# Second-half FFN norm by token columns and a diagonal spread, an in-place final scale with the last multiply split over Vector and Pool, and a reordered start-up

A Trainium2 kernel in raw Bass, reviewed for correctness before it was run.

## The reference

~~~python
import jax, jax.numpy as jnp
from jax import lax
import numpy as np
D_MODEL = 1024
BATCH = 1
SEQ = 1024
DEPTH = 1
CHUNK = 64
PLE_DIM = 256
EPS = 1e-6
LRU_WIDTH = D_MODEL // 2
LRU_BLOCKS = 8
LRU_BLOCK = LRU_WIDTH // LRU_BLOCKS
CONV_WIDTH = 4
LRU_C = 8.0
N_Q_HEADS = 8
N_KV_HEADS = 2
HEAD_DIM = 64
Q_GROUP = N_Q_HEADS // N_KV_HEADS
WINDOW = 128
WINDOW_CHUNKS = WINDOW // CHUNK
ATTN_WIDTH = N_Q_HEADS * HEAD_DIM
KV_WIDTH = N_KV_HEADS * HEAD_DIM
MIX_WIDTH = LRU_WIDTH + ATTN_WIDTH
IN_WIDTH = 2 * LRU_WIDTH + ATTN_WIDTH + 2 * KV_WIDTH
D_FF = 4 * D_MODEL
NEG_INF = -1e30
kernel_name = "hymba_rglru_swa_sink_alibi_block"
def rmsnorm(x, g):
    xf = x.astype(jnp.float32)
    y = xf * lax.rsqrt(jnp.mean(xf * xf, axis=-1, keepdims=True) + EPS)
    return (y * g.astype(jnp.float32)).astype(x.dtype)
def causal_depthwise_conv(x, w, b):
    s = x.shape[1]
    xp = jnp.pad(x, ((0, 0), (CONV_WIDTH - 1, 0), (0, 0)))
    out = b
    for k in range(CONV_WIDTH):
        out = out + xp[:, k:k + s] * w[k]
    return out
def _lin_rec_combine(e1, e2):
    a1, b1 = e1
    a2, b2 = e2
    return a1 * a2, a2 * b1 + b2
def rg_lru(x, w_a, b_a, w_i, b_i, lam):
    bsz, s, _ = x.shape
    xb = x.reshape(bsz, s, LRU_BLOCKS, LRU_BLOCK)
    r = jax.nn.sigmoid((jnp.einsum('bsnc,ncd->bsnd', xb, w_a).reshape(bsz, s, LRU_WIDTH) + b_a).astype(jnp.float32))
    ig = jax.nn.sigmoid((jnp.einsum('bsnc,ncd->bsnd', xb, w_i).reshape(bsz, s, LRU_WIDTH) + b_i).astype(jnp.float32))
    log_a = LRU_C * r * jax.nn.log_sigmoid(lam.astype(jnp.float32))
    a = jnp.exp(log_a)
    mult = jnp.sqrt(-jnp.expm1(2.0 * log_a))
    bterm = mult * (ig * x.astype(jnp.float32))
    _, h = lax.associative_scan(_lin_rec_combine, (a, bterm), axis=1)
    return h.astype(x.dtype)
def alibi_slopes(n_heads):
    return jnp.power(2.0, -8.0 * jnp.arange(1, n_heads + 1, dtype=jnp.float32) / n_heads)
def chunk_window_attention(q, k, v, sinks):
    bsz, s = q.shape[:2]
    nc = s // CHUNK
    pad = (WINDOW_CHUNKS - 1) * CHUNK
    kw = WINDOW_CHUNKS * CHUNK
    qc = q.reshape(bsz, nc, CHUNK, N_KV_HEADS, Q_GROUP, HEAD_DIM)
    kp = jnp.pad(k, ((0, 0), (pad, 0), (0, 0), (0, 0))).reshape(bsz, nc + WINDOW_CHUNKS - 1, CHUNK, N_KV_HEADS, HEAD_DIM)
    vp = jnp.pad(v, ((0, 0), (pad, 0), (0, 0), (0, 0))).reshape(bsz, nc + WINDOW_CHUNKS - 1, CHUNK, N_KV_HEADS, HEAD_DIM)
    kb = jnp.concatenate([kp[:, w:w + nc] for w in range(WINDOW_CHUNKS)], axis=2)
    vb = jnp.concatenate([vp[:, w:w + nc] for w in range(WINDOW_CHUNKS)], axis=2)
    scores = jnp.einsum('bcqhgd,bckhd->bhgcqk', qc, kb,
                        preferred_element_type=jnp.float32) * (HEAD_DIM ** -0.5)
    qi = jnp.arange(CHUNK)
    kj = jnp.arange(kw)
    dist = jnp.abs(pad + qi[:, None] - kj[None, :]).astype(jnp.float32)
    slopes = alibi_slopes(N_Q_HEADS).reshape(N_KV_HEADS, Q_GROUP)
    bias = -slopes[:, :, None, None, None] * dist[None, None, None]
    key_pos = jnp.arange(nc)[:, None] * CHUNK - pad + kj[None, :]
    valid = (key_pos >= 0)[None, None, None, :, None, :]
    scores = jnp.where(valid, scores + bias[None], NEG_INF)
    sink = jnp.broadcast_to(sinks.astype(jnp.float32).reshape(1, N_KV_HEADS, Q_GROUP, 1, 1, 1),
                            scores.shape[:-1] + (1,))
    probs = jax.nn.softmax(jnp.concatenate([scores, sink], axis=-1), axis=-1)[..., :kw]
    out = jnp.einsum('bhgcqk,bckhd->bcqhgd', probs.astype(v.dtype), vb)
    return out.reshape(bsz, s, ATTN_WIDTH)
def setup_inputs(seed: int = 0) -> dict:
    key = jax.random.key(seed)
    ks = jax.random.split(key, 24)
    f32 = jnp.float32
    def nrm(k, shape, scale):
        return jax.random.normal(k, shape, f32) * scale
    def gain(k, shape):
        return 1.0 + 0.05 * jax.random.normal(k, shape, f32)
    a0 = jax.random.uniform(ks[10], (DEPTH, LRU_WIDTH), f32, 0.9, 0.999)
    base = a0 ** (1.0 / LRU_C)
    lam = jnp.log(base) - jnp.log1p(-base)
    return {
        "x": nrm(ks[0], (BATCH, SEQ, D_MODEL), 1.0),
        "p": nrm(ks[1], (DEPTH, BATCH, SEQ, PLE_DIM), 1.0),
        "g_mix": gain(ks[2], (DEPTH, D_MODEL)),
        "w_in": nrm(ks[3], (DEPTH, D_MODEL, IN_WIDTH), D_MODEL ** -0.5),
        "w_conv": nrm(ks[4], (DEPTH, CONV_WIDTH, LRU_WIDTH), CONV_WIDTH ** -0.5),
        "b_conv": nrm(ks[5], (DEPTH, LRU_WIDTH), 0.02),
        "w_lru_a": nrm(ks[6], (DEPTH, LRU_BLOCKS, LRU_BLOCK, LRU_BLOCK), LRU_BLOCK ** -0.5),
        "b_lru_a": nrm(ks[7], (DEPTH, LRU_WIDTH), 0.02),
        "w_lru_i": nrm(ks[8], (DEPTH, LRU_BLOCKS, LRU_BLOCK, LRU_BLOCK), LRU_BLOCK ** -0.5),
        "b_lru_i": nrm(ks[9], (DEPTH, LRU_WIDTH), 0.02),
        "lru_lambda": lam,
        "sinks": nrm(ks[11], (DEPTH, N_Q_HEADS), 0.5),
        "g_lru_out": gain(ks[12], (DEPTH, LRU_WIDTH)),
        "g_attn_out": gain(ks[13], (DEPTH, ATTN_WIDTH)),
        "w_out": nrm(ks[14], (DEPTH, MIX_WIDTH, D_MODEL), MIX_WIDTH ** -0.5),
        "g_ffn": gain(ks[15], (DEPTH, D_MODEL)),
        "w_ff1": nrm(ks[16], (DEPTH, D_MODEL, D_FF), D_MODEL ** -0.5),
        "w_ff2": nrm(ks[17], (DEPTH, D_FF, D_MODEL), D_FF ** -0.5),
        "g_ple": gain(ks[18], (DEPTH, D_MODEL)),
        "w_ple_gate": nrm(ks[19], (DEPTH, D_MODEL, D_MODEL), D_MODEL ** -0.5),
        "w_ple_proj": nrm(ks[20], (DEPTH, PLE_DIM, D_MODEL), PLE_DIM ** -0.5),
        "g_final": gain(ks[21], (D_MODEL,)),
    }
def reference(x, p, g_mix, w_in, w_conv, b_conv, w_lru_a, b_lru_a, w_lru_i, b_lru_i,
              lru_lambda, sinks, g_lru_out, g_attn_out, w_out, g_ffn, w_ff1, w_ff2,
              g_ple, w_ple_gate, w_ple_proj, g_final):
    bsz, s, _ = x.shape
    o1 = LRU_WIDTH
    o2 = 2 * LRU_WIDTH
    o3 = o2 + ATTN_WIDTH
    o4 = o3 + KV_WIDTH
    for i in range(DEPTH):
        h = rmsnorm(x, g_mix[i])
        z = h @ w_in[i]
        lx, lg = z[..., :o1], z[..., o1:o2]
        q = z[..., o2:o3].reshape(bsz, s, N_Q_HEADS, HEAD_DIM)
        k = z[..., o3:o4].reshape(bsz, s, N_KV_HEADS, HEAD_DIM)
        v = z[..., o4:].reshape(bsz, s, N_KV_HEADS, HEAD_DIM)
        lx = causal_depthwise_conv(lx, w_conv[i], b_conv[i])
        y_lru = rg_lru(lx, w_lru_a[i], b_lru_a[i], w_lru_i[i], b_lru_i[i], lru_lambda[i])
        y_lru = rmsnorm(y_lru * jax.nn.gelu(lg), g_lru_out[i])
        y_att = rmsnorm(chunk_window_attention(q, k, v, sinks[i]), g_attn_out[i])
        x = x + jnp.concatenate([y_lru, y_att], axis=-1) @ w_out[i]
        h = rmsnorm(x, g_ffn[i])
        x = x + jnp.square(jax.nn.relu(h @ w_ff1[i])) @ w_ff2[i]
        gate = jax.nn.sigmoid(rmsnorm(x, g_ple[i]) @ w_ple_gate[i])
        x = x + gate * (p[i] @ w_ple_proj[i])
    return rmsnorm(x, g_final)
_drawn_inputs = setup_inputs
def setup_inputs(seed=0):
    import zlib
    import numpy as np
    out = dict(_drawn_inputs(seed))
    spreads = {}
    factors = {'b_lru_a': 21.369, 'b_lru_i': 8.0, 'g_ple': 25.929}
    for name, (base, spread) in spreads.items():
        noise = np.random.default_rng([zlib.crc32(name.encode()), seed]).standard_normal(out[name].shape)
        drawn = base * np.exp(spread * noise) if base else spread * noise
        out[name] = __import__('jax').numpy.asarray(drawn.astype(out[name].dtype))
    for name, factor in factors.items():
        out[name] = (out[name] * factor).astype(out[name].dtype)
    return out
~~~

## The kernel before

This version passed the check below.

Parts that the change does not touch are left out, as marked.

~~~python
from contextlib import ExitStack
import numpy as np
import concourse.bass as bass
from concourse import mybir
F32 = mybir.dt.float32
F32R = mybir.dt.float32r
ALU = mybir.AluOpType
ACT = mybir.ActivationFunctionType
AX = mybir.AxisListType
P = 128
SEQ = 1024
D = 1024
KD = D // P
HALF = SEQ // 2
LRU = D // 2
LT = LRU // P
ATT = D // 2
HD = 64
NQ, NKV = 8, 2
CHUNK = 64
KVW = NKV * HD
IN_W = 2 * LRU + ATT + 2 * KVW
FF = 4 * D
PLE = 256
EPS = 1e-6
NEG_INF = -1e30
UNITS = SEQ // (2 * CHUNK)
PAD = CHUNK
PIECE = 2048
HP = PIECE // 2
QP = HP // 2
STAGES = 4
IN_PIECES = IN_W // 256
OUT_PIECES = 4
FF_BLOCK = 256
FF_BLOCKS = FF // FF_BLOCK
GATE_PIECES = D // 256
PARTS = ((0, HALF), (HALF, HALF // 2), (HALF + HALF // 2, HALF // 2))
LAST = len(PARTS) - 1
FF_FIRST = IN_PIECES + OUT_PIECES
GATE_FIRST = FF_FIRST + 2
IN_GROUPS = 4 * IN_PIECES
L_GROUPS = 16
A_GROUPS = 16
L0 = IN_GROUPS
A0 = L0 + L_GROUPS
MAIN_GROUPS = A0 + A_GROUPS
IN_BANKS = 4
OUT_BANKS = 3
A_BANKS = (1, 2, 0, 3)
FIRST_FF = (1, 2, 0, 3)
GATE_AT = [7, 10, 13, 16]
H_MIX, H_LRU, H_ATT, H_PLE = 0, 16, 24, 32
SS_MIX, SS_LRU, SS_ATT, SS_FFN, SS_PLE, SS_FIN = 0, 2, 4, 6, 8, 10
SQ_TILES = [8, 8, 4, 4, 4, 4, 8, 8, 8, 8] + [12, 4, 4]
SQ_BY = [sum(SQ_TILES[:n + 1]) for n in range(len(SQ_TILES))]
RING = 2
GATE_TOKENS = (PARTS[0], (HALF, HALF), PARTS[1], PARTS[2])
CELLS = [(m, t) for t in (0, 1) for m in range(4)] + [(m, 0) for m in range(4, KD)] + [
    (m, t) for t in (2, 3) for m in range(4, KD)]
LATE_CELLS = [c for c in CELLS if c[1] > 0]
GATE_BANKS = (0, 1, 5, 6)
SP_STORES, ACT_STORES = (slice(0, 2), slice(4, 6)), (slice(2, 4), slice(6, 8))
POOL_OUT, DVE_OUT = (6, 7), range(6)
LAST_HALVES = PARTS[LAST][1] // P
FIN_BANKS = (4, 5)
RING_FREE = 2
SPLIT_SUMS = (SS_MIX, SS_MIX + 1, SS_ATT, SS_ATT + 1, SS_FFN, SS_PLE, SS_PLE + 1)
PRODUCTS = 7
WARM, WARM_END = 9, 7
VEC = {}
for _name, _n in (("g_mix", KD), ("w_conv", 4 * LT), ("b_conv", LT), ("b_lru_a", LT), ("b_lru_i", LT),
                  ("lru_lambda", LT), ("g_lru_out", LT), ("g_attn_out", LT), ("g_ffn", KD), ("g_ple", KD),
                  ("g_final", KD), ("sinks", 8)):
    VEC[_name] = slice(sum(v.stop - v.start for v in VEC.values()), sum(v.stop - v.start for v in VEC.values()) + _n)
NVEC = sum(v.stop - v.start for v in VEC.values())
def build(nc, x, p, vectors, gates_w, w_in, w_out, w_ff1, w_ff2, w_ple_gate, w_ple_proj, alibi, out):
    ctx = ExitStack()
    with ctx:
        KB = 1024
# ... lines 81 to 83 left out
        def sem(name):
            return ctx.enter_context(nc.semaphore(name))
        XT, HH, HL, WH, WL, ST = 0, 32 * KB, 64 * KB, 96 * KB, 112 * KB, 128 * KB
        T, Y, G, Q = 144 * KB, 160 * KB, 176 * KB, 192 * KB
        KV = 208 * KB
# ... lines 89 to 161 left out
        bank = [ctx.enter_context(nc.psum_tensor(f"bank{i}", [P, HALF], F32)) for i in range(8)]
# ... lines 163 to 191 left out
            sem(n) for n in ("att_normed", "ffn_scaled", "ffn_high", "ffn_ready"))
        w1_in, w1_high, w1_split, s_made, w2_in, w2_high, w2_split, prod_done = (
            sem(n) for n in ("w1_in", "w1_high", "w1_split", "s_made", "w2_in", "w2_high", "w2_split", "prod_done"))
        p1_read, p5_read, u2_made, u3_made, c22_made, c12_made, c11_read, c21_made = (
            sem(n) for n in ("p1_read", "p5_read", "u2_made", "u3_made", "c22_made", "c12_made", "c11_read",
                             "c21_made"))
        t_made, t_high, t_ready = ({i: sem(f"{n}{i}") for i in (1, 2, 3, 4)} for n in ("t_made", "t_high", "t_ready"))
        u_scaled = sem("u_scaled")
        fin_diagonal, fin_spread, fin_kept = (sem(n) for n in ("fin_diagonal", "fin_spread", "fin_kept"))
        relu_done, u_sq, u_ready, y_added, pp_ready, gate_scaled, x_gated, fin_ready = (
            sem(n) for n in ("relu_done", "u_sq", "u_ready", "y_added", "pp_ready", "gate_scaled", "x_gated",
                             "fin_ready"))
        def half(hf):
            return slice(hf * HALF, (hf + 1) * HALF)
        def w1_quarter(ring, q):
            return ring[:, FF_FIRST % 2, :].rearrange("p (k m c) -> p k m c", k=KD, m=2)[
                :, LT * (q // 2):LT * (q // 2 + 1), q % 2, :]
        def left(i, w, c):
            return (w1_quarter(w, 0), c[:, 1], c[:, 0], w1_quarter(w, 1), c[:, 2], w1_quarter(w, 2),
# ... lines 211 to 263 left out
        def piece_free(eng, n):
# ... lines 265 to 270 left out
            else:
                eng.wait_ge(main_done, A0 + 12 + 4 * (n - IN_PIECES - 2))
        def tokens(part):
            return slice(PARTS[part][0], sum(PARTS[part]))
        def span(n):
            return (half(n % 2), HALF) if n < SS_FIN else (tokens(n - SS_FIN), PARTS[n - SS_FIN][1])
        def ring_tile(ring, q):
            return ring[:, q % RING, :] if q < SQ_BY[SS_FIN] else ring[:, q % RING, 0:PARTS[LAST][1]]
        def result(k, part):
            return xT[:, k, tokens(part)]
        def cell(q):
            m, t = CELLS[q]
            first, width = GATE_TOKENS[t]
            return m, t, slice(first, first + width), width
        def scaled(k):
            width = PARTS[LAST][1]
            if k in POOL_OUT:
                return xT[:, k, tokens(LAST)]
            return bank[(7, 0, 1)[k // 2]][:, k % 2 * width:(k % 2 + 1) * width]
        def fin_column(c):
            return lam[:, 3, c:c + 1]
        def fin_diag(c):
            first = tokens(LAST).start + c * P
            return r_fin[:, first:first + P]
        def cell_square(q):
            return sq2[:, (SQ_BY[SS_FIN - 1] + q) % RING, 0:cell(q)[3]]
        def add_square(eng, n, i, ring, total):
            q = SQ_BY[n] - SQ_TILES[n] + i
            if n >= 2 and i == 0:
                eng.wait_ge(ss_done, n - 1)
            eng.wait_ge(sq_done, q + 1)
            if q >= 1:
                eng.wait_ge(sq_used, q)
            dst, src = total[:, span(n)[0]], ring_tile(ring, q)
            if i == 0:
                eng.tensor_copy(dst, src).then_inc(sq_used, 1)
            else:
                eng.tensor_tensor(dst, dst, src, ALU.add).then_inc(sq_used, 1)
        block = ctx.enter_context(nc.Block())
        @block.sync
        def _(sp):
            def load_x(i):
                hf, k = i // 4, 2 * (i % 4)
                sp.dma_start(xT[:, k:k + 2, half(hf)], x.rearrange("(k p) t -> p k t", p=P)[:, k:k + 2, half(hf)]
                             ).then_inc(x_in[i], 16)
            def load_half(s, src):
                if s >= STAGES:
                    sp.wait_ge(w_split, s - STAGES + 1)
                sp.dma_start(stage[:, s % STAGES, :], src).then_inc(stage_in[s % STAGES], 16)
            def load_piece(n, w, i):
                for h in range(2):
                    load_half(2 * n + h, w[i, h])
            sp.dma_start(stage[:, 0, 0:QP], w_in[0, 0, :, 0:QP]).then_inc(first_w_in, 16)
            sp.dma_start(xT[:, 1, half(0)], x[P:2 * P, half(0)]).then_inc(x_in[0], 16)
            sp.dma_start(stage[:, 0, QP:HP], w_in[0, 0, :, QP:HP]).then_inc(stage_in[0], 16)
            for k in (2, 3):
                sp.dma_start(xT[:, k, half(0)], x[k * P:(k + 1) * P, half(0)]).then_inc(
                    x_in[1] if k == 2 else third_x_in, 16)
            for s in range(1, 4):
                if s > 1:
                    load_x(s)
                load_half(s, w_in[place(s)])
            for i in range(4, 8):
                load_x(i)
            for n in range(2, IN_PIECES):
                load_piece(n, w_in, n)
                if n == 2:
                    sp.dma_start(gate_w[:, :, :, :], gates_w).then_inc(gatew_in, 16)
            load_piece(IN_PIECES, w_out, 0)
            sp.wait_ge(y_normed, LT)
            sp.dma_start(bias[:, :], alibi).then_inc(bias_in, 16)
            for i in range(1, OUT_PIECES):
                load_piece(IN_PIECES + i, w_out, i)
            load_piece(FF_FIRST, w_ff1, 0)
            load_piece(FF_FIRST + 1, w_ff2, 0)
            def load_w1(b):
                for h in range(2):
                    sp.dma_start(w_raw[:, FF_FIRST % 2, h * HP:(h + 1) * HP], w_ff1[b, h]).then_inc(w1_in, 16)
            def load_w2(b):
                sp.wait_ge(ff2_done, 16 * b)
                for h in range(2):
                    sp.dma_start(w_raw[:, (FF_FIRST + 1) % 2, h * HP:(h + 1) * HP], w_ff2[b, h]).then_inc(w2_in, 16)
            sp.wait_ge(ff1_done, 4)
            load_w1(1)
            load_w2(1)
            with sp.Fori(2, FF_BLOCKS) as b:
                sp.wait_ge(prod_done, PRODUCTS * b - PRODUCTS)
                load_w1(b)
                load_w2(b)
            sp.wait_ge(prod_done, PRODUCTS * (FF_BLOCKS - 2) + 3)
            sp.dma_start(pT[:, :, :], p.rearrange("(k q) t -> q k t", q=P)).then_inc(p_in, 16)
            for h in range(2):
                sp.dma_start(pw_raw[:, h * HP:(h + 1) * HP], w_ple_proj[0, h]).then_inc(pw_in, 16)
            sp.wait_ge(prod_done, PRODUCTS * (FF_BLOCKS - 2) + 5)
            for i in range(GATE_PIECES):
                load_half(2 * (GATE_FIRST + i), w_ple_gate[i, 0])
                if i == 0:
                    sp.wait_ge(u_scaled, 4 * (FF_BLOCKS - 1))
                load_half(2 * (GATE_FIRST + i) + 1, w_ple_gate[i, 1])
            out_tiles = out.rearrange("(k p) t -> p k t", p=P)
            for part in range(LAST):
                for pair in range(KD // 2):
                    k = 2 * pair
                    sp.wait_ge(out_ready[k], part + 1)
                    sp.wait_ge(out_ready[k + 1], part + 1)
                    sp.dma_start(out_tiles[:, k:k + 2, tokens(part)], result(slice(k, k + 2), part)
                                 ).then_inc(out_done[pair], 16)
            for run in SP_STORES:
                for k in range(run.start, run.stop):
                    sp.wait_ge(out_ready[k], LAST + 1)
                sp.dma_start(out_tiles[:, run, tokens(LAST)], result(run, LAST)).then_inc(last_done, 16)
            for pair in range(KD // 2):
                sp.wait_ge(out_done[pair], 16 * LAST)
            sp.wait_ge(last_done, 16 * (len(SP_STORES) + len(ACT_STORES)))
        @block.gpsimd
        def _(pool):
# ... lines 387 to 471 left out
            def final_add(q):
                m, t, tok, _ = cell(q)
                if m == 0:
                    pool.wait_ge(ss_done, SS_PLE + t + 1)
                pool.wait_ge(sq_done, SQ_BY[SS_FIN - 1] + q + 1)
                pool.wait_ge(sq_used, SQ_BY[SS_FIN - 1] + q)
                dst = acc2[:, tok]
                if m == 0:
                    pool.tensor_copy(dst, cell_square(q)).then_inc(sq_used, 1)
                else:
                    pool.tensor_tensor(dst, dst, cell_square(q), ALU.add).then_inc(sq_used, 1)
            for q in range(len(CELLS) - 2):
                final_add(q)
            pool.wait_ge(x_scaled, KD)
            pool.wait_ge(fin_kept, 1)
            for k in POOL_OUT:
                pool.tensor_tensor(result(k, LAST), xT[:, k, tokens(LAST)], r_fin[:, tokens(LAST)], ALU.mult
                                   ).then_inc(out_ready[k], 1)
        @block.tensor
        def _(pe):
            def passes(o, whi, wlo, hh, hl, first, last, onto=False):
                pe.matmul(o, whi, hh, start=first, stop=False, skip_group_check=onto)
                pe.matmul(o, whi, hl, start=False, stop=False, skip_group_check=onto)
                return pe.matmul(o, wlo, hh, start=False, stop=last, skip_group_check=onto)
            def group(g, n, kt, m, hf, k_h, h_first, ready, middle=None):
                cols = PIECE // kt
                o, before = main_bank(g)
# ... lines 499 to 515 left out
            def first_half():
                pe.wait_ge(first_high, 1)
                pe.wait_ge(h_high, H_MIX + 1)
                for m in range(2):
                    pe.matmul(bank[m][:, :], w_hi[:, 0, m * P:(m + 1) * P], h_hi[:, 0, half(0)], start=True,
                              stop=False)
                pe.wait_ge(first_low, 1)
                for m in range(2):
                    pe.matmul(bank[m][:, :], w_lo[:, 0, m * P:(m + 1) * P], h_hi[:, 0, half(0)], start=False,
                              stop=False)
                pe.wait_ge(h_ready, H_MIX + 1)
                for m in range(2):
                    pe.matmul(bank[m][:, :], w_hi[:, 0, m * P:(m + 1) * P], h_lo[:, 0, half(0)], start=False,
                              stop=False)
                for s in range(4):
# ... lines 531 to 533 left out
                    for k in range(4 * h + (s == 0), 4 * h + 4):
                        if s == 0 and k == 2:
                            pe.wait_ge(w_split, 1)
                        if n == 0:
                            pe.wait_ge(h_ready, H_MIX + k + 1)
                        for m in range(2):
                            c = k * 256 + m * P
                            last = passes(bank[2 * n + m][:, :], w_hi[:, n, c:c + P], w_lo[:, n, c:c + P],
                                          h_hi[:, k, half(0)], h_lo[:, k, half(0)], k == 0, k == KD - 1)
                            if k == KD - 1:
                                last.then_inc(main_done, 1)
            def sum_rows(n, total, b):
                if n >= 1:
                    pe.wait_ge(rms_done, n)
                tok, width = span(n)
                if n in SPLIT_SUMS:
# ... lines 550 to 700 left out
            pe.sem_inc(y_added, 4)
            pe.wait_ge(rms_done, SS_ATT + 2)
            pe.wait_ge(w_split, 2 * (FF_FIRST + 1))
            for hf in range(2):
# ... lines 705 to 707 left out
                for k, m in [(k, m) for k in range(KD) for m in range(2)]:
                    if m == 0:
                        pe.wait_ge(ffn_ready, KD * hf + k + 1)
                    c = k * 256 + m * P
                    last = passes(bank[FIRST_FF[2 * hf + m]][:, :], w_hi[:, n1, c:c + P], w_lo[:, n1, c:c + P],
                                  h_hi[:, k, half(hf)], h_lo[:, k, half(hf)], k == 0, k == KD - 1)
                    if k == KD - 1:
                        last.then_inc(ff1_done, 1)
                    if hf == 0 and m == 1 and k == 6:
                        sum_rows(SS_FFN + 1, acc, 7)
            pe.wait_ge(rms_done, SS_FFN + 2)
            pe.wait_ge(w_split, 2 * (FF_FIRST + 2))
            ff2(0)
            pe.wait_ge(relu_done, 4 + 4)
            for i in range(PRODUCTS):
                if i in (1, 2, 3, 6):
                    pe.wait_ge(t_ready[(0, 2, 1, 3, 0, 0, 4)[i]], LT)
                product(1, i)
            pe.wait_ge(w2_split, 2)
            ff2(1)
            with pe.Fori(2, FF_BLOCKS) as b:
# ... lines 729 to 737 left out
            pe.wait_ge(c21_made, FF_BLOCKS - 1)
            def gate(q, middle=None):
                m, t, tok, width = cell(q)
                n = GATE_FIRST + m // 2
# ... lines 742 to 756 left out
                last.then_inc(gate_done, 1)
            def project(j, m, tok, width):
                if j == 0:
                    pe.wait_ge(pw_ready, 2)
# ... lines 761 to 794 left out
            pe.wait_ge(gate_scaled, len(CELLS) - 1)
            pe.wait_ge(sq_used, SQ_BY[n] - 2)
            pe.wait_ge(rms_done, n)
            def column_sums(c, src, first, last):
                return pe.matmul(bank[FIN_BANKS[c]][:, 0:1], src[:, c * P:(c + 1) * P], ones[:, 0:1], start=first, stop=last)
            for _ in range(WARM_END):
                pe.matmul(bank[5][:, 0:P], ones[:, :], ones[:, :], start=True, stop=True)
            for c in range(LAST_HALVES):
                column_sums(c, acc2[:, tok], True, False)
            pe.wait_ge(sq_done, SQ_BY[n] - 1)
            for c in range(LAST_HALVES):
                column_sums(c, ring_tile(sq2, SQ_BY[n] - 2), False, False)
            pe.wait_ge(last_square, 1)
            for c in range(LAST_HALVES):
                column_sums(c, ring_tile(sq2, SQ_BY[n] - 1), False, True).then_inc(ss_done, 1)
            for c in range(LAST_HALVES):
                pe.wait_ge(fin_diagonal, c + 1)
                pe.matmul(bank[6][:, c * P:(c + 1) * P], ones[:, :], fin_diag(c), start=True, stop=True
                          ).then_inc(fin_spread, 1)
        @block.scalar
        def _(act):
            def high(s):
                n, h = place(s)
                act.wait_ge(stage_in[s % STAGES], stage_count(s))
                o = h * HP
                hi = w_hi[:, slot(n), o:o + HP]
                act.activation(hi, stage[:, s % STAGES, :], ACT.Copy).then_inc(w_high, 1)
            def stage_count(s):
                return 16 * (s // STAGES + 1)
            def split_high(i, src, scale, k, hf):
                dst = h_hi[:, k, half(hf)]
                if H_ATT <= i < H_PLE:
                    dst = by_chunk(dst)
                if scale is None:
                    act.activation(dst, src, ACT.Copy).then_inc(h_high, 1)
                else:
                    act.activation(dst, src, ACT.Copy, scale=scale).then_inc(h_high, 1)
            def square(q, ring, src):
                if q >= RING:
                    act.wait_ge(sq_used, q - RING + 1)
                act.activation(ring_tile(ring, q), src, ACT.Square).then_inc(sq_done, 1)
            def unit_square(u):
                act.wait_ge(o_read, u + 1)
                square(SQ_BY[SS_ATT - 1] + u, sq, qT[:, 2 * u:2 * u + 2, :, :].rearrange("p c j q -> p (c j q)"))
            def total_head(n):
                src, hi, _ = total_parts(n)
                act.wait_ge(sq_used, SQ_BY[n])
                act.activation(hi, src, ACT.Copy).then_inc(total_high, 1)
            def root(n, b, dst, width):
                act.wait_ge(ss_done, n + 1)
                tok, cols = span(n)
                act.activation(dst[:, tok], bank[b][:, 0:cols], ACT.Sqrt, bias=eps[:, 0:1],
                               scale=1.0 / width).then_inc(rms_done, 1)
            act.dma_start(xT[:, 0, half(0)], x[0:P, half(0)]).then_inc(first_x_in, 16)
            act.dma_start(vec[:, :], vectors).then_inc(vec_in, 16)
            act.wait_ge(consts, 3)
            act.activation(lam[:, 2, :], ones[:, 0:LT], ACT.Square)
            act.wait_ge(first_w_in, 16)
            act.activation(w_hi[:, 0, 0:QP], stage[:, 0, 0:QP], ACT.Copy).then_inc(first_high, 1)
            act.wait_ge(vec_in, 16)
            act.wait_ge(first_x_in, 16)
            def mix_high(k, hf):
                if (k % 2 == 0) if hf or k > 1 else (k == 1):
                    act.wait_ge(x_in[4 * hf + k // 2], 16)
                if hf == 0 and k == 3:
                    act.wait_ge(third_x_in, 16)
                split_high(H_MIX + KD * hf + k, xT[:, k, half(hf)], v_mix[:, k:k + 1], k, hf)
            def mix_square(k, hf):
                square(KD * hf + k, sq, xT[:, k, half(hf)])
            mix_high(0, 0)
            mix_high(1, 0)
            act.wait_ge(stage_in[0], 16)
            act.activation(w_hi[:, 0, QP:HP], stage[:, 0, QP:HP], ACT.Copy).then_inc(w_high, 1)
            mix_high(2, 0)
            mix_square(0, 0)
            mix_high(3, 0)
            high(1)
            for k in range(1, 4):
                mix_square(k, 0)
# ... lines 874 to 883 left out
            for k in range(KD):
                mix_high(k, 1)
                mix_square(k, 1)
                if k == 1:
                    act.activation(ones_r[:, :], ones[:, :], ACT.Copy).then_inc(ones_ready, 1)
                    total_head(SS_MIX)
            root(SS_MIX, 7, r_mix, D)
            total_head(SS_MIX + 1)
            root(SS_MIX + 1, 7, r_mix, D)
            act.wait_ge(lam_abs, 1)
            act.activation(lam[:, 1, :], lam[:, 0, :], ACT.Exp, scale=-1.0).then_inc(lam_exp, 1)
            def lru_gates(j):
                if j >= 1:
                    act.wait_ge(state_done, j)
                for hf in range(2):
                    for i, (dst, bv) in enumerate(((lru_r, v_ba), (lru_i, v_bi))):
                        act.wait_ge(gates_done, 4 * j + 2 * hf + i + 1)
                        if i == 0:
                            act.activation(dst[:, half(hf)], bank[4 + 2 * hf][:, :], ACT.Sigmoid,
                                           bias=bv[:, j:j + 1]).then_inc(gates_sig, 1)
                        else:
                            act.activation(dst[gate_block(0, 0), half(hf)], bank[5 + 2 * hf][gate_block(1, 0), :],
                                           ACT.Sigmoid, bias=bv[gate_block(0, 0), j:j + 1])
                            act.activation(dst[gate_block(0, 1), half(hf)], bank[5 + 2 * hf][gate_block(1, 1), :],
                                           ACT.Sigmoid, bias=bv[gate_block(0, 1), j:j + 1]).then_inc(gates_sig, 1)
                act.wait_ge(lam_ready, 1)
                act.wait_ge(gates_sig, 4 * j + 4)
                act.activation(lru_u[:, :], lru_r[:, :], ACT.Tanh, scale=c_tanh[:, j:j + 1]).then_inc(lru_tanh, 1)
                act.wait_ge(lru_tanh, j + 1)
                act.activation(lru_r[:, :], lru_r[:, :], ACT.Exp, scale=c_exp[:, j:j + 1]).then_inc(lru_exp, 1)
            for g in range(IN_GROUPS):
                if g % 4 == 0 and g >= 4:
# ... lines 916 to 1033 left out
                    high(2 * FF_FIRST + 1)
                if k == 4:
                    act.wait_ge(w_split, 2 * (FF_FIRST + 1))
                    root(SS_FFN, 7, r_ffn, D)
            for k in range(LT, KD):
                ffn_split(k, 1)
            piece_free(act, 10)
            high(2 * FF_FIRST + 2)
            high(2 * FF_FIRST + 3)
            root(SS_FFN + 1, 7, r_ffn, D)
            for k in range(KD):
                ffn_scale(k, 1)
            def first_square(j):
                act.wait_ge(relu_done, 4 + j + 1)
                if j >= 2:
                    act.wait_ge(u_ready, RING_FREE + j - 1)
                act.activation(u_hi[:, j % 2, half(j // 2)], relu[:, j % 2, :], ACT.Square).then_inc(u_high, 1)
                act.activation(usq[:, j % 2, :], relu[:, j % 2, :], ACT.Square).then_inc(u_sq, 1)
            first_square(0)
            first_square(1)
            def t_high_part(i):
                for k in range(LT):
                    act.wait_ge(t_made[i], k + 1)
                    if i == 2:
                        act.wait_ge(ffn_ready, KD + k + 1)
                    act.activation(t_hi[i][:, k, :], t_raw[i][:, k, :], ACT.Copy).then_inc(t_high[i], 1)
            def w1_high_part(b, i):
                if i in (1, 2, 3, 4):
                    act.wait_ge(s_made, 4 * b + ((0, 2, 1, 3, 4)[i] - 4))
                else:
                    act.wait_ge(w1_in, 32 * b)
                act.activation(left(i, w_hi, s_hi), left(i, w_raw, s_raw), ACT.Copy).then_inc(w1_high, 1)
            def hidden_high(b, i, src):
                act.wait_ge(u_scaled, 4 * b + (i - 3))
                act.activation(u_hi[:, (1, 0, 0, 1)[i], half((0, 0, 1, 1)[i])], src, ACT.Square).then_inc(u_high, 1)
                act.activation(src, src, ACT.Square).then_inc(u_sq, 1)
            def embedding_high():
# ... lines 1071 to 1075 left out
                for h in range(2):
                    o = slice(h * HP, (h + 1) * HP)
                    act.activation(pw_hi[:, o], pw_raw[:, o], ACT.Copy).then_inc(pw_high, 1)
            def ff_block(b, last=False):
                done = PRODUCTS * b - PRODUCTS
                act.wait_ge(prod_done, done + 1)
                act.wait_ge(u_ready, 4 * b + RING_FREE)
                act.activation(relu[:, 0, :], bank[0][:, :], ACT.Copy).then_inc(p1_read, 1)
                act.wait_ge(w2_in, 32 * b)
                for h in range(2):
# ... lines 1086 to 1088 left out
                act.wait_ge(prod_done, done + 3)
                act.activation(relu[:, 1, :], bank[3][:, :], ACT.Copy).then_inc(p5_read, 1)
                hidden_high(b, 0, relu[:, 1, :])
                hidden_high(b, 1, usq[:, 1, :])
                act.wait_ge(prod_done, done + 6)
                act.activation(late[:, 0, :], bank[0][:, :], ACT.Copy).then_inc(c11_read, 1)
                hidden_high(b, 2, late[:, 0, :])
                hidden_high(b, 3, late[:, 1, :])
# ... lines 1097 to 1143 left out
            def final_square(q):
                m, _, tok, _ = cell(q)
                act.wait_ge(x_gated, 2 * (q + 1))
                act.wait_ge(sq_used, SQ_BY[SS_FIN - 1] + q - 1)
                act.activation(cell_square(q), xT[:, m, tok], ACT.Square).then_inc(sq_done, 1)
            def final_scale(k):
                if k < KD - 1:
                    act.wait_ge(sq_done, SQ_BY[SS_FIN - 1] + CELLS.index((k, 1 if k < 4 else 3)) + 1)
                else:
                    act.wait_ge(last_square, 1)
                x_k = xT[:, k, tokens(LAST)]
                act.activation(scaled(k), x_k, ACT.Copy, scale=v_fin[:, k:k + 1]).then_inc(x_scaled, 1)
            for q in range(len(CELLS)):
                if q in (14, 17):
# ... lines 1158 to 1172 left out
                    final_square(q)
                if 16 <= q < 19:
                    for k in (2 * (q - 16), 2 * (q - 16) + 1):
                        final_scale(k)
            for c in range(LAST_HALVES):
                act.wait_ge(ss_done, SS_FIN + LAST + c + 1)
                act.activation(fin_column(c), bank[FIN_BANKS[c]][:, 0:1], ACT.Sqrt, bias=eps[:, 0:1], scale=1.0 / D
                               ).then_inc(rms_done, 1)
            final_scale(KD - 1)
            for run in ACT_STORES:
                for k in range(run.start, run.stop):
                    act.wait_ge(out_ready[k], LAST + 1)
                act.dma_start(out.rearrange("(k p) t -> p k t", p=P)[:, run, tokens(LAST)], result(run, LAST)
                              ).then_inc(last_done, 16)
        @block.vector
        def _(dve):
            chained = [0]
            def link(ins):
                chained[0] += 1
                ins.then_inc(dve_chain, 1)
                dve.wait_ge(dve_chain, chained[0])
            def split_low(i, src, scale, k, hf):
                dve.wait_ge(h_high, i + 1)
                o, hi = h_lo[:, k, half(hf)], h_hi[:, k, half(hf)]
                if H_ATT <= i < H_PLE:
# ... lines 1198 to 1203 left out
            def w_low(s):
# ... lines 1205 to 1208 left out
                dve.tensor_tensor(w_lo[:, slot(n), o:o + HP], stage[:, s % STAGES, :], w_hi[:, slot(n), o:o + HP],
                                  ALU.subtract).then_inc(w_split, 1)
            def invert(n, dst):
                dve.wait_ge(rms_done, n + 1)
                link(dve.reciprocal(dst[:, span(n)[0]], dst[:, span(n)[0]]))
            def evac(g):
# ... lines 1215 to 1228 left out
            def decay():
# ... lines 1230 to 1240 left out
                link(dve.scalar_tensor_tensor(out=s, in0=s, scalar=2.0, in1=e, op0=ALU.mult, op1=ALU.add))
                dve.tensor_scalar(c_tanh, s, 4.0, None, ALU.mult).then_inc(dve_chain, 1)
                chained[0] += 1
                dve.wait_ge(dve_chain, chained[0])
                dve.tensor_scalar(c_exp, s, -8.0, None, ALU.mult).then_inc(lam_ready, 1)
            def conv(j):
                dve.wait_ge(main_free, 5 + j if j < 2 else 8)
# ... lines 1248 to 1259 left out
            def decays(j):
# ... lines 1261 to 1264 left out
                link(dve.scalar_tensor_tensor(out=lru_u[:, :], in0=lru_r[:, :], scalar=1.0, in1=lru_u[:, :],
                                              op0=ALU.add, op1=ALU.mult))
                dve.tensor_scalar(lru_u[:, :], lru_u[:, :], 1e-34, None, ALU.max).then_inc(lru_m2, 1)
                dve.wait_ge(conv_done, j + 1)
                dve.wait_ge(gates_done, 4 * j + 4)
                link(dve.tensor_tensor(yl(j), lru_i[:, :], yl(j), ALU.mult))
            def states(j):
                dve.wait_ge(lru_root, j + 1)
                link(dve.tensor_tensor(yl(j), yl(j), lru_u[:, :], ALU.mult))
                dve.tensor_tensor_scan(yl(j), lru_r[:, :], yl(j), 0.0, ALU.mult, ALU.add).then_inc(state_done, 1)
            dve.memset(kT[:, 0:PAD], 0.0).then_inc(pads_ready, 1)
            dve.memset(vT[:, 0:PAD], 0.0).then_inc(pads_ready, 1)
            dve.wait_ge(first_high, 1)
            dve.tensor_tensor(w_lo[:, 0, 0:QP], stage[:, 0, 0:QP], w_hi[:, 0, 0:QP], ALU.subtract
                              ).then_inc(first_low, 1)
            dve.wait_ge(vec_in, 16)
            def mix_low(k, hf):
                split_low(H_MIX + KD * hf + k, xT[:, k, half(hf)], v_mix[:, k:k + 1], k, hf)
            mix_low(0, 0)
            mix_low(1, 0)
            dve.wait_ge(w_high, 1)
            dve.tensor_tensor(w_lo[:, 0, QP:HP], stage[:, 0, QP:HP], w_hi[:, 0, QP:HP], ALU.subtract
                              ).then_inc(w_split, 1)
            mix_low(2, 0)
            add_square(dve, SS_MIX, 0, sq, acc)
# ... lines 1290 to 1326 left out
            def norm_y(hf):
                for j in range(LT):
                    dve.wait_ge(sq_done, SQ_BY[SS_LRU + hf] - 3 + j)
                    dve.scalar_tensor_tensor(out=yl(j)[:, half(hf)], in0=yl(j)[:, half(hf)],
                                             scalar=v_lru[:, j:j + 1], in1=r_lru[:, half(hf)],
# ... lines 1332 to 1566 left out
                relu_scale(c21, 1)
                strassen_low(b, 3, c21)
            def add_ff(b, q):
                hf, m = q // KD, q % KD
                dve.wait_ge(ff2_done, 16 * b + (q + 1))
                dst = xT[:, m, half(hf)]
                dve.tensor_tensor(dst, bank[4 + q % 4][:, :], dst, ALU.add).then_inc(y_added, 1)
            first_relu(0)
            first_relu(1)
            w_low(2 * FF_FIRST + 2)
            invert(SS_FFN + 1, r_ffn)
            hidden_low(0)
            hidden_low(1)
            for i in (3, 1):
                for k in range(LT):
                    t_make(i, k)
            first_relu(2)
            first_relu(3)
            add_ff(0, 0)
            add_ff(0, 1)
            hidden_low(3)
            add_ff(0, 2)
            for q in range(3, 16):
                n = q - 3
                if n < LT:
                    t_make(2, n)
# ... lines 1593 to 1645 left out
            def out_tile(k, part):
                dve.scalar_tensor_tensor(out=result(k, part), in0=xT[:, k, tokens(part)], scalar=v_fin[:, k:k + 1],
                                         in1=r_fin[:, tokens(part)], op0=ALU.mult, op1=ALU.mult
                                         ).then_inc(out_ready[k], 1)
            for q in range(0, len(CELLS), 2):
                gate_scale(q)
# ... lines 1652 to 1681 left out
            dve.wait_ge(x_gated, 2 * (q + 1))
            dve.wait_ge(sq_used, SQ_BY[SS_FIN - 1] + q - 1)
            dve.tensor_tensor(cell_square(q), x_last, x_last, ALU.mult).then_inc(last_square, 1)
            for k in range(2, KD - 2):
                out_tile(k, 1)
            dve.wait_ge(rms_done, SS_FIN + LAST + LAST_HALVES)
            columns = lam[:, 3, 0:LAST_HALVES]
            dve.reciprocal(columns, columns).then_inc(fin_ready, 1)
            dve.wait_ge(fin_ready, 1)
            for c in range(LAST_HALVES):
                dve.tensor_scalar(fin_diag(c), ident[:, :], fin_column(c), None, ALU.mult).then_inc(fin_diagonal, 1)
            for k in range(KD - 2, KD):
                out_tile(k, 1)
            dve.wait_ge(fin_spread, LAST_HALVES)
            r_last = r_fin[:, tokens(LAST)]
            dve.tensor_copy(r_last, bank[6][:, 0:PARTS[LAST][1]]).then_inc(fin_kept, 1)
            dve.wait_ge(fin_kept, 1)
            dve.wait_ge(x_scaled, KD - 2)
            for k in DVE_OUT:
                dve.tensor_tensor(result(k, LAST), scaled(k), r_last, ALU.mult
                                  ).then_inc(out_ready[k], 1)
def kernel(**inputs):
    import concourse.bacc as bacc
    from concourse.bass_utils import run_bass_kernel_spmd
    f = {n: np.asarray(a) for n, a in inputs.items()}
    def pieces(w, kt):
        rows, cols = w.shape
        c = PIECE // kt
        w = w.reshape(rows // (kt * P), 2, kt // 2, P, cols // c, c)
# ... lines 1711 to 1740 left out
    dist = np.abs(CHUNK + np.tile(np.arange(CHUNK), 2)[:, None] - np.arange(2 * CHUNK)[None, :])
# ... lines 1742 to 1744 left out
    args = {n: nc.dram_tensor(f"in_{n}", a.shape, mybir.dt.from_np(a.dtype), kind="ExternalInput").ap()
            for n, a in arrays.items()}
    out = nc.dram_tensor("out_x", (D, SEQ), F32, kind="ExternalOutput").ap()
# ... lines 1748 to 1751 left out
~~~

## The change

The change shortens three serial spots. The second-half FFN norm takes its root and reciprocal on a [128, 4] column tile, and ones-times-diagonal matmuls in bank 6 then spread the result back over the partitions. At the end, the gain scaling is done in place in `xT`. Vector multiplies tiles 0 to 6 straight from bank 6, while ScalarE copies a second spread from bank 7 into `r_fin` for Pool's tile 7. At the start, the vectors and the second x tile swap DMA queues, and Vector makes the first high part so that ScalarE can go on with the weights.

~~~diff
--- before.py
+++ after.py
@@ -60,9 +60,9 @@
     (m, t) for t in (2, 3) for m in range(4, KD)]
 LATE_CELLS = [c for c in CELLS if c[1] > 0]
 GATE_BANKS = (0, 1, 5, 6)
 SP_STORES, ACT_STORES = (slice(0, 2), slice(4, 6)), (slice(2, 4), slice(6, 8))
-POOL_OUT, DVE_OUT = (6, 7), range(6)
+POOL_OUT, DVE_OUT = (7,), range(7)
 LAST_HALVES = PARTS[LAST][1] // P
 FIN_BANKS = (4, 5)
 RING_FREE = 2
 SPLIT_SUMS = (SS_MIX, SS_MIX + 1, SS_ATT, SS_ATT + 1, SS_FFN, SS_PLE, SS_PLE + 1)
@@ -197,8 +197,10 @@
                              "c21_made"))
         t_made, t_high, t_ready = ({i: sem(f"{n}{i}") for i in (1, 2, 3, 4)} for n in ("t_made", "t_high", "t_ready"))
         u_scaled = sem("u_scaled")
         fin_diagonal, fin_spread, fin_kept = (sem(n) for n in ("fin_diagonal", "fin_spread", "fin_kept"))
+        ffn_inverse, ffn_diagonal, ffn_spread, ffn_kept = (
+            sem(n) for n in ("ffn_inverse", "ffn_diagonal", "ffn_spread", "ffn_kept"))
         relu_done, u_sq, u_ready, y_added, pp_ready, gate_scaled, x_gated, fin_ready = (
             sem(n) for n in ("relu_done", "u_sq", "u_ready", "y_added", "pp_ready", "gate_scaled", "x_gated",
                              "fin_ready"))
         def half(hf):
@@ -282,12 +284,11 @@
             m, t = CELLS[q]
             first, width = GATE_TOKENS[t]
             return m, t, slice(first, first + width), width
         def scaled(k):
-            width = PARTS[LAST][1]
-            if k in POOL_OUT:
-                return xT[:, k, tokens(LAST)]
-            return bank[(7, 0, 1)[k // 2]][:, k % 2 * width:(k % 2 + 1) * width]
+            return xT[:, k, tokens(LAST)]
+        def ffn_tokens(c):
+            return slice(HALF + c * P, HALF + (c + 1) * P)
         def fin_column(c):
             return lam[:, 3, c:c + 1]
         def fin_diag(c):
             first = tokens(LAST).start + c * P
@@ -320,9 +321,9 @@
             def load_piece(n, w, i):
                 for h in range(2):
                     load_half(2 * n + h, w[i, h])
             sp.dma_start(stage[:, 0, 0:QP], w_in[0, 0, :, 0:QP]).then_inc(first_w_in, 16)
-            sp.dma_start(xT[:, 1, half(0)], x[P:2 * P, half(0)]).then_inc(x_in[0], 16)
+            sp.dma_start(vec[:, :], vectors).then_inc(vec_in, 16)
             sp.dma_start(stage[:, 0, QP:HP], w_in[0, 0, :, QP:HP]).then_inc(stage_in[0], 16)
             for k in (2, 3):
                 sp.dma_start(xT[:, k, half(0)], x[k * P:(k + 1) * P, half(0)]).then_inc(
                     x_in[1] if k == 2 else third_x_in, 16)
@@ -484,8 +485,9 @@
                 final_add(q)
             pool.wait_ge(x_scaled, KD)
             pool.wait_ge(fin_kept, 1)
             for k in POOL_OUT:
+                pool.wait_ge(out_ready[k], LAST)
                 pool.tensor_tensor(result(k, LAST), xT[:, k, tokens(LAST)], r_fin[:, tokens(LAST)], ALU.mult
                                    ).then_inc(out_ready[k], 1)
         @block.tensor
         def _(pe):
@@ -713,10 +715,22 @@
                                   h_hi[:, k, half(hf)], h_lo[:, k, half(hf)], k == 0, k == KD - 1)
                     if k == KD - 1:
                         last.then_inc(ff1_done, 1)
                     if hf == 0 and m == 1 and k == 6:
-                        sum_rows(SS_FFN + 1, acc, 7)
+                        pe.wait_ge(rms_done, SS_FFN + 1)
+                        pe.wait_ge(sq_used, SQ_BY[SS_FFN + 1])
+                        for c in range(LT):
+                            column = pe.matmul(bank[7][:, c:c + 1], acc[:, ffn_tokens(c)], ones[:, 0:1], start=True,
+                                               stop=True)
+                        column.then_inc(ss_done, 1)
+                    if hf == 1 and m == 1 and k == 3:
+                        for c in range(LT):
+                            pe.wait_ge(ffn_diagonal, c + 1)
+                            spread = pe.matmul(bank[6][:, c * P:(c + 1) * P], ones[:, :], r_ffn[:, ffn_tokens(c)],
+                                               start=True, stop=True)
+                        spread.then_inc(ffn_spread, 1)
             pe.wait_ge(rms_done, SS_FFN + 2)
+            pe.wait_ge(ffn_kept, 1)
             pe.wait_ge(w_split, 2 * (FF_FIRST + 2))
             ff2(0)
             pe.wait_ge(relu_done, 4 + 4)
             for i in range(PRODUCTS):
@@ -806,12 +820,13 @@
                 column_sums(c, ring_tile(sq2, SQ_BY[n] - 2), False, False)
             pe.wait_ge(last_square, 1)
             for c in range(LAST_HALVES):
                 column_sums(c, ring_tile(sq2, SQ_BY[n] - 1), False, True).then_inc(ss_done, 1)
-            for c in range(LAST_HALVES):
-                pe.wait_ge(fin_diagonal, c + 1)
-                pe.matmul(bank[6][:, c * P:(c + 1) * P], ones[:, :], fin_diag(c), start=True, stop=True
-                          ).then_inc(fin_spread, 1)
+            for b in (6, 7):
+                for c in range(LAST_HALVES):
+                    pe.wait_ge(fin_diagonal, c + 1)
+                    pe.matmul(bank[b][:, c * P:(c + 1) * P], ones[:, :], fin_diag(c), start=True, stop=True
+                              ).then_inc(fin_spread, 1)
         @block.scalar
         def _(act):
             def high(s):
                 n, h = place(s)
@@ -845,24 +860,23 @@
                 tok, cols = span(n)
                 act.activation(dst[:, tok], bank[b][:, 0:cols], ACT.Sqrt, bias=eps[:, 0:1],
                                scale=1.0 / width).then_inc(rms_done, 1)
             act.dma_start(xT[:, 0, half(0)], x[0:P, half(0)]).then_inc(first_x_in, 16)
-            act.dma_start(vec[:, :], vectors).then_inc(vec_in, 16)
+            act.dma_start(xT[:, 1, half(0)], x[P:2 * P, half(0)]).then_inc(x_in[0], 16)
             act.wait_ge(consts, 3)
             act.activation(lam[:, 2, :], ones[:, 0:LT], ACT.Square)
             act.wait_ge(first_w_in, 16)
             act.activation(w_hi[:, 0, 0:QP], stage[:, 0, 0:QP], ACT.Copy).then_inc(first_high, 1)
             act.wait_ge(vec_in, 16)
-            act.wait_ge(first_x_in, 16)
             def mix_high(k, hf):
                 if (k % 2 == 0) if hf or k > 1 else (k == 1):
                     act.wait_ge(x_in[4 * hf + k // 2], 16)
                 if hf == 0 and k == 3:
                     act.wait_ge(third_x_in, 16)
                 split_high(H_MIX + KD * hf + k, xT[:, k, half(hf)], v_mix[:, k:k + 1], k, hf)
             def mix_square(k, hf):
                 square(KD * hf + k, sq, xT[:, k, half(hf)])
-            mix_high(0, 0)
+            act.wait_ge(h_high, H_MIX + 1)
             mix_high(1, 0)
             act.wait_ge(stage_in[0], 16)
             act.activation(w_hi[:, 0, QP:HP], stage[:, 0, QP:HP], ACT.Copy).then_inc(w_high, 1)
             mix_high(2, 0)
@@ -1039,11 +1053,15 @@
                 ffn_split(k, 1)
             piece_free(act, 10)
             high(2 * FF_FIRST + 2)
             high(2 * FF_FIRST + 3)
-            root(SS_FFN + 1, 7, r_ffn, D)
+            act.wait_ge(ss_done, SS_FFN + 2)
+            act.activation(lam[:, 3, :], bank[7][:, 0:LT], ACT.Sqrt, bias=eps[:, 0:1], scale=1.0 / D
+                           ).then_inc(rms_done, 1)
             for k in range(KD):
                 ffn_scale(k, 1)
+            act.wait_ge(ffn_spread, 1)
+            act.activation(r_ffn[:, half(1)], bank[6][:, :], ACT.Copy).then_inc(ffn_kept, 1)
             def first_square(j):
                 act.wait_ge(relu_done, 4 + j + 1)
                 if j >= 2:
                     act.wait_ge(u_ready, RING_FREE + j - 1)
@@ -1178,8 +1196,10 @@
                 act.wait_ge(ss_done, SS_FIN + LAST + c + 1)
                 act.activation(fin_column(c), bank[FIN_BANKS[c]][:, 0:1], ACT.Sqrt, bias=eps[:, 0:1], scale=1.0 / D
                                ).then_inc(rms_done, 1)
             final_scale(KD - 1)
+            act.wait_ge(fin_spread, 2 * LAST_HALVES)
+            act.activation(r_fin[:, tokens(LAST)], bank[7][:, 0:PARTS[LAST][1]], ACT.Copy).then_inc(fin_kept, 1)
             for run in ACT_STORES:
                 for k in range(run.start, run.stop):
                     act.wait_ge(out_ready[k], LAST + 1)
                 act.dma_start(out.rearrange("(k p) t -> p k t", p=P)[:, run, tokens(LAST)], result(run, LAST)
@@ -1273,12 +1293,14 @@
                 link(dve.tensor_tensor(yl(j), yl(j), lru_u[:, :], ALU.mult))
                 dve.tensor_tensor_scan(yl(j), lru_r[:, :], yl(j), 0.0, ALU.mult, ALU.add).then_inc(state_done, 1)
             dve.memset(kT[:, 0:PAD], 0.0).then_inc(pads_ready, 1)
             dve.memset(vT[:, 0:PAD], 0.0).then_inc(pads_ready, 1)
+            dve.wait_ge(vec_in, 16)
+            dve.wait_ge(first_x_in, 16)
+            dve.tensor_scalar(h_hi[:, 0, half(0)], xT[:, 0, half(0)], v_mix[:, 0:1], None, ALU.mult).then_inc(h_high, 1)
             dve.wait_ge(first_high, 1)
             dve.tensor_tensor(w_lo[:, 0, 0:QP], stage[:, 0, 0:QP], w_hi[:, 0, 0:QP], ALU.subtract
                               ).then_inc(first_low, 1)
-            dve.wait_ge(vec_in, 16)
             def mix_low(k, hf):
                 split_low(H_MIX + KD * hf + k, xT[:, k, half(hf)], v_mix[:, k:k + 1], k, hf)
             mix_low(0, 0)
             mix_low(1, 0)
@@ -1572,15 +1594,21 @@
                 dst = xT[:, m, half(hf)]
                 dve.tensor_tensor(dst, bank[4 + q % 4][:, :], dst, ALU.add).then_inc(y_added, 1)
             first_relu(0)
             first_relu(1)
+            dve.wait_ge(rms_done, SS_FFN + 2)
+            dve.reciprocal(lam[:, 3, :], lam[:, 3, :]).then_inc(ffn_inverse, 1)
+            dve.wait_ge(ffn_inverse, 1)
+            for c in range(LT):
+                dve.tensor_scalar(r_ffn[:, ffn_tokens(c)], ident[:, :], lam[:, 3, c:c + 1], None, ALU.mult
+                                  ).then_inc(ffn_diagonal, 1)
             w_low(2 * FF_FIRST + 2)
-            invert(SS_FFN + 1, r_ffn)
             hidden_low(0)
             hidden_low(1)
             for i in (3, 1):
                 for k in range(LT):
                     t_make(i, k)
+            dve.wait_ge(ffn_kept, 1)
             first_relu(2)
             first_relu(3)
             add_ff(0, 0)
             add_ff(0, 1)
@@ -1692,13 +1720,11 @@
                 dve.tensor_scalar(fin_diag(c), ident[:, :], fin_column(c), None, ALU.mult).then_inc(fin_diagonal, 1)
             for k in range(KD - 2, KD):
                 out_tile(k, 1)
             dve.wait_ge(fin_spread, LAST_HALVES)
-            r_last = r_fin[:, tokens(LAST)]
-            dve.tensor_copy(r_last, bank[6][:, 0:PARTS[LAST][1]]).then_inc(fin_kept, 1)
-            dve.wait_ge(fin_kept, 1)
-            dve.wait_ge(x_scaled, KD - 2)
+            r_last = bank[6][:, 0:PARTS[LAST][1]]
             for k in DVE_OUT:
+                dve.wait_ge(x_scaled, k + 1)
                 dve.tensor_tensor(result(k, LAST), scaled(k), r_last, ALU.mult
                                   ).then_inc(out_ready[k], 1)
 def kernel(**inputs):
     import concourse.bacc as bacc
~~~

## The check

The check is the build for the chip, then a run in the instruction-level simulator with its race detector on. The run must end, and the outputs must be finite and agree with the reference within bounds. The ways it can end:

A. it passes
B. a data race: two accesses to the same memory (SBUF, PSUM or DRAM) that nothing orders, a PSUM bank conflict among them
C. a semaphore race: a wait that different increments can meet, or an increment or clear that is not ordered with a wait and can change what the wait sees
D. deadlock or hang: instructions wait on each other for ever, whether the build finds the cycle, the simulator stops, or the run times out
E. NaN or inf turns up in an output or on the way
F. wrong values: finite, but they differ from the reference by more than the check allows
G. a read of memory that was never written or still holds another tile's data, or an access out of bounds
H. the build refuses the kernel: no space, an operand or instruction that the hardware rules do not allow, or a check of the builder such as low-precision accumulation
I. the chip stops the program with an error

## The review, before the run

**Start-up.** `h_high` now has two incrementing engines.
- Vector raises it to 1 after `dve.wait_ge(vec_in, 16)` and `dve.wait_ge(first_x_in, 16)`. ScalarE runs `act.wait_ge(h_high, H_MIX + 1)` before its own first increment, so count 1 is always Vector's and count 2 is always ScalarE's.
- ScalarE lost its `first_x_in` wait, yet `mix_square(0, 0)` still reads `xT[:, 0]`. The order is transitive: DMA, Vector, `h_high`, ScalarE.
- `x_in[0]` still receives one DMA of 16, and `mix_high(1, 0)` waits for it. `mix_low(0, 0)` waits on `h_high` before it reads Vector's own write.
- `h_hi` is now rounded by Vector instead of ScalarE for one tile. The low part subtracts the stored high part, so the split closes as long as Vector's write rounds to the matmul dtype. Vector already writes the matmul operands `w_lo` and `h_lo`.

**FFN sums.**
- PE waits `rms_done` 7, so ScalarE has finished with bank 7. It also waits `sq_used` 48, which is `SQ_BY[7]`.
- Four one-column matmuls each start and stop. The Trainium skill's PSUM page says a start clears status bits over the bank and not data, so columns 0 to 2 survive.
- One `ss_done` and one `rms_done` are still issued for this norm, so the later counts, up to 14 at the end, are unchanged.
- Layout: `lam[p, 3, c]` holds token HALF + 128c + p. Identity times that column, summed by ones, puts each inverse at its own token on every partition.

**FFN cycle check.**
- Vector now waits `rms_done` 8 before `w_low(24)`. ScalarE must first pass `high(24)` and `high(25)`. Their loads need `w_split` 21 and 22, and 24 is already reached.
- PE at hf 1, k 3 waits for four diagonals. Besides `rms_done` 8, Vector needs only `first_relu(0)` and `first_relu(1)`, which depend on `ff1_done` 1 and 2 from hf 0.
- ScalarE's `ffn_spread` wait precedes `first_square(0)`. Vector meets `hidden_low(0)` only after the diagonals, so no cycle forms.

**FFN buffers.**
- Bank 6 is outside `FIRST_FF` (1, 2, 0, 3). `pe.wait_ge(ffn_kept, 1)` holds `ff2(0)` until ScalarE has read it.
- `r_ffn` half 1 goes Vector diagonal, PE read, ScalarE copy, Vector read. `ffn_diagonal`, `ffn_spread` and `ffn_kept` order these steps.
- The reciprocal's same-engine dependency is covered by `ffn_inverse`.
- `lam[:, 3]` is next written at the final norm, far behind these reads.

**Final scaling.**
- `final_scale(k)` now overwrites `xT[:, k, 768:1024]` for every k. It waits for the square of the cell covering those tokens: cells 4 to 7 for k below 4, cells 16 to 18 for k 4 to 6, and `last_square` for k 7. Those squares waited on `x_gated`.
- `out_tile(k, 1)` and the part-1 stores use tokens 512 to 767, so the bytes are disjoint.
- `x_scaled` order: the old wait of 6 served tiles 0 to 5, and tile 7 is visibly last. Tile 6 is therefore seventh, and `dve.wait_ge(x_scaled, k + 1)` is exact. The call for tile 6 lies in omitted lines.

**Final spread.**
- `fin_spread` 2 means bank 6 is complete, and 4 means bank 7 is. Vector reads bank 6 while PE writes bank 7, so there is no conflict.
- ScalarE overwrites the diagonals in `r_fin` only after count 4, when all PE reads are done.
- Vector's final multiply has one PSUM input, which is legal.
- Bank 7's old ScalarE writes are gone. PE reaches it after `rms_done` 12 and Vector's late `fin_diagonal`.
- `fin_kept` no longer comes from Vector, so it no longer orders Vector's increments of `out_ready[7]` before Pool's. The new `pool.wait_ge(out_ready[k], LAST)` restores that with count 2.

**Build.** Four semaphores are added and the total is not visible. The one-column fp32 matmul and the in-place forms already occur elsewhere.

**Least trusted place:** the Vector-made first high part and its shared `h_high` count. Next come the omitted earlier users of bank 6.

Chances: A 86%, B 4%, C 2%, D 2%, E 1%, F 3%, G 0.5%, H 1%, I 0.5%.

Forecast: A

## The result

The version passed the check. It also gave the right result on a Trainium2 chip.

## Which parts matter

Each of these was run through the same check:

- the change without its part at lines 717 to 849 (from `sum_rows(SS_FFN + 1, acc, 7)`) of the kernel before: failed with a data race ("RaceCondition: Single-core race (core 0) / WRITE(vec_111) without proper synchronization with prior op WRITE(vec_111) that updates vec_in to 16, but this WRITE only waited on vec_in >= 0. Both are SDMA packets (numbered per (queue, engine) ring, over the whole run, in the order their producers registered them): prior is packets on HWDGE queue of SP (qSPDynamicHW) engines 0,1,2,3,4,5,6,7,8,9,10,11,12,13,14,15 (#1 on engine 0); current is packets on HWDGE queue of Activation (qActDynamicHW) engines 0,1,2,3,4,5,6,7,8,9,10,11,12,13,14,15 (#1 on engine 0): di")
- the change without its part at lines 855 to 1046 (from `act.wait_ge(first_x_in, 16)`) of the kernel before: failed with a data race ("RaceCondition: Single-core race (core 0) / WRITE(h_hi_50) without proper synchronization with prior op WRITE(h_hi_50) which is Activation instruction #5, but this WRITE is only synchronized with Activation instructions through #0. / Prior Instruction I-3612 : ACT Activation wait:S[first_x_in]>=16 out=[dt.float32r@h_hi_50_set:[[8192, 128], [1, 512]]] in=[dt.float32@xT_49_set:[[8192, 128], [1, 512]], 0, dt.float32@vec_111_set:[[80, 128], [1, 1]], 0] func=ActivationFunctionType.Copy  update:S[h_high]++1")
- the change without its part at lines 1576 to 1701 (from `w_low(2 * FF_FIRST + 2)`) of the kernel before: read memory that it had not written, or went out of bounds ("RuntimeError: Attempt to read data for sbuf tensor r_ffn_72 (id: 29) accessed memory that's potentially conflicting with /   - stage_54 (line 83, ")

## Why

The version passed the check and was right on a Trainium2 chip. Three runs each left out a block of the change. Each stops at its first fault, so it says nothing about the other lines of its block.

**Start-up loads.** With the part at lines 717 to 849 left out, ScalarE kept its old load of `vec` while SP had the new one. Two DMAs on different queues wrote `vec` with nothing between them, and the detector named the two writes and `vec_in`. In the full change `vec` has one writer, on SP, and `xT[:, 1, half(0)]` moves to ScalarE's queue. `vec_in` and `x_in[0]` therefore still count one DMA of 16 each.

**First high part.** With the part at lines 855 to 1046 left out, ScalarE still ran `mix_high(0, 0)` beside Vector's new write. The detector reported two unordered writes of `h_hi`. At that point the full change leaves only Vector's write, and `act.wait_ge(h_high, H_MIX + 1)` holds ScalarE until count 1, so its own increments start at 2. That wait also carries the order from `first_x_in` to ScalarE's later read of `xT[:, 0]`. The message gives `h_hi` as float32r.

**FFN inverse.** With the part at lines 1576 to 1701 left out, Vector still ran `invert(SS_FFN + 1, r_ffn)`, but ScalarE's root now goes to `lam[:, 3, :]`. The read of `r_ffn` was refused as potentially conflicting with `stage`, so the two tensors share bytes. In the full change Vector writes each of the four diagonals into `r_ffn` half 1 before PE reads it. The older `act.wait_ge(w_split, 2 * (FF_FIRST + 1))` before `root(SS_FFN, 7, r_ffn, D)` fits the sharing: counts up to 24 retire halves up to 23. The exact offset is in lines left out.

From there the order is `ffn_diagonal`, `ffn_spread`, `ffn_kept`. ScalarE overwrites the diagonals only after the spread, and PE starts `ff2(0)` only after `ffn_kept`.

The place of the diagonals also matters. On Vector they come before `hidden_low(0)`; on ScalarE the `ffn_spread` wait comes before `first_square(0)`. If `hidden_low(0)` waits for that square, as its place suggests, moving the diagonals after it would close a cycle through PE. That was not run, and the body of `hidden_low` is left out.

**Final spread.** `fin_spread` reaches 2 when bank 6 is complete and 4 when bank 7 is. Vector waits for 2 and reads bank 6; ScalarE waits for 4, reads bank 7 and overwrites `r_fin`, which held the diagonals. A wait for 2 on ScalarE would let it touch bank 7 and the diagonals while PE still uses them (not run).

**Final multiply.** Vector's bank 6 operand is its only PSUM input, because `scaled(k)` now lies in `xT`. The Trainium skill's PSUM page says that a second PSUM tensor input reads as zeros, without an error. Leaving `scaled(k)` in a bank would have given the multiply two PSUM inputs (not run).

**Pool's tile 7.** `fin_kept` now comes from ScalarE and no longer follows Vector's `out_tile(7, 1)`. `pool.wait_ge(out_ready[k], LAST)` keeps Pool's increment third. Without it, SP's wait for count 2 could be met by Pool's increment while Vector's tile was unfinished (not run).

**Not settled.** No run removed a single wait, so the finer orders rest on reading. Omitted uses of banks 6 and 7, and the call of `final_scale(6)`, are covered only by the pass and the chip run.

## On a chip

This version also gave the right result on a Trainium2 chip, so the question is closed for the run that was made. In general a simulator pass does not show how engines overlap in real time on a chip, and the Trainium skill's PSUM page says that colliding accesses end with an error status, wrong reads or dropped writes. That nothing collides here rests on the waits in the code, on the check's race detector, which counts a PSUM bank conflict as a race, and on that one chip result; no repeated chip runs are shown.

## The review in hindsight

The forecast of A was right. The deciding step was following each replaced dependency to its new carrier: `h_high` for the first tile, the three-semaphore chain for `r_ffn`, counts 2 and 4 of `fin_spread`, and the new Pool wait on `out_ready[7]`. The second run with a part left out failed at the start-up place the review trusted least: with ScalarE's old write kept, the two writes of `h_hi` raced. It does not test the shared `h_high` count of the full change.

One thing went unconsidered. The review ordered the accesses to `r_ffn` among themselves but did not ask whether `r_ffn` shares bytes with another tensor. The third run shows that it does, with `stage`. The offsets are in lines left out, so the review could not have settled it, although `act.wait_ge(w_split, 2 * (FF_FIRST + 1))` placed just before `root(SS_FFN, 7, r_ffn, D)` hints at it.

## What to carry to other kernels

When work or a load moves from one engine or queue to another, check that the old writer is gone and, where a wait takes less than a shared semaphore's total, that different increments cannot meet it; two of the runs with a part left out failed on a doubled write. When a result moves to a new buffer, look for every reader of the old one: in the third run with a part left out, a leftover `invert` read `r_ffn` bytes that still belonged to `stage`. When an operand moves into PSUM, recount the PSUM tensor inputs of each Vector instruction, since the Trainium skill's PSUM page says that the chip reads a second one as zeros without an error.
